# A change to a kernel

A Trainium2 kernel in raw Bass. Each change is traced through the code before it is run; then its result is given, and at the end why.

## The inputs

From the reference program:

~~~python
D_MODEL = 1024
BATCH = 1
SEQ = 512
DEPTH = 1
N_FOURIER_GROUPS = 4
FOURIER_GROUP_DIM = 128
FOURIER_WIDTH = N_FOURIER_GROUPS * FOURIER_GROUP_DIM
DIL_PATTERNS = ((128, 1), (512, 4), (2048, 16))
N_DIL_GROUPS = 3
HEADS_PER_DIL_GROUP = 4
DIL_HEAD_DIM = 64
DIL_HEADS = N_DIL_GROUPS * HEADS_PER_DIL_GROUP
DIL_WIDTH = DIL_HEADS * DIL_HEAD_DIM
DIL_OUT_WIDTH = HEADS_PER_DIL_GROUP * DIL_HEAD_DIM
MEM_LEN = 256
MEM_HEADS = 4
MEM_HEAD_DIM = 128
MEM_WIDTH = MEM_HEADS * MEM_HEAD_DIM
N_BRANCHES = 3
COL_A_END = FOURIER_WIDTH
COL_B_END = COL_A_END + 3 * DIL_WIDTH
COL_C_END = COL_B_END + MEM_WIDTH
COL_TOTAL = COL_C_END + N_BRANCHES * D_MODEL
REL_BUCKETS = 32
REL_MAX_DIST = 1024
PEER_HEADS = 8
PEER_KEYS = 128
PEER_EXPERTS = PEER_KEYS * PEER_KEYS
PEER_QUERY_DIM = 128
PEER_HALF = PEER_QUERY_DIM // 2
PEER_TOPK = 16
PEER_CHUNK = 128
ALPHA = (2.0 * DEPTH) ** 0.25
BETA = (8.0 * DEPTH) ** -0.25
LN_EPS = 1e-5
NEG_INF = -1e30
_drawn_inputs = setup_inputs
def setup_inputs(seed: int = 0) -> dict:
    key = jax.random.key(seed)
    ks = jax.random.split(key, 24)
    f32 = jnp.float32
    def nrm(k, shape, scale):
        return jax.random.normal(k, shape, f32) * scale
    return {
        "x": nrm(ks[0], (BATCH, SEQ, D_MODEL), 1.0),
        "mem": nrm(ks[1], (BATCH, MEM_LEN, D_MODEL), 1.0),
        "rel_bias": nrm(ks[2], (REL_BUCKETS, DIL_HEADS), 0.5),
        "ln0_g": 1.0 + nrm(ks[3], (D_MODEL,), 0.02),
        "ln0_b": nrm(ks[4], (D_MODEL,), 0.02),
        "w_in": nrm(ks[5], (DEPTH, D_MODEL, COL_TOTAL), D_MODEL ** -0.5),
        "b_in": nrm(ks[6], (DEPTH, COL_TOTAL), 0.02),
        "w_a": nrm(ks[7], (DEPTH, FOURIER_WIDTH, D_MODEL), FOURIER_WIDTH ** -0.5),
        "w_b": nrm(ks[8], (DEPTH, DIL_OUT_WIDTH, D_MODEL), DIL_OUT_WIDTH ** -0.5),
        "w_c": nrm(ks[9], (DEPTH, MEM_WIDTH, D_MODEL), MEM_WIDTH ** -0.5),
        "w_mem_kv": nrm(ks[10], (DEPTH, D_MODEL, 2 * MEM_WIDTH), D_MODEL ** -0.5),
        "w_o": nrm(ks[11], (DEPTH, D_MODEL, D_MODEL), BETA * D_MODEL ** -0.5),
        "ln1_g": 1.0 + nrm(ks[12], (DEPTH, D_MODEL), 0.02),
        "ln1_b": nrm(ks[13], (DEPTH, D_MODEL), 0.02),
        "w_pq": nrm(ks[14], (DEPTH, D_MODEL, PEER_HEADS * PEER_QUERY_DIM), D_MODEL ** -0.5),
        "sub_keys1": nrm(ks[15], (DEPTH, PEER_KEYS, PEER_HALF), PEER_HALF ** -0.5),
        "sub_keys2": nrm(ks[16], (DEPTH, PEER_KEYS, PEER_HALF), PEER_HALF ** -0.5),
        "u_tab": nrm(ks[17], (DEPTH, PEER_EXPERTS, D_MODEL), D_MODEL ** -0.5),
        "v_tab": nrm(ks[18], (DEPTH, PEER_EXPERTS, D_MODEL), BETA),
        "ln2_g": 1.0 + nrm(ks[19], (DEPTH, D_MODEL), 0.02),
        "ln2_b": nrm(ks[20], (DEPTH, D_MODEL), 0.02),
    }
def setup_inputs(seed=0):
    import zlib
    import numpy as np
    out = dict(_drawn_inputs(seed))
    spreads = {}
    factors = {'b_in': 3.191, 'ln2_g': 2.836, 'ln2_b': 2.949}
    for name, (base, spread) in spreads.items():
        noise = np.random.default_rng([zlib.crc32(name.encode()), seed]).standard_normal(out[name].shape)
        drawn = base * np.exp(spread * noise) if base else spread * noise
        out[name] = __import__('jax').numpy.asarray(drawn.astype(out[name].dtype))
    for name, factor in factors.items():
        out[name] = (out[name] * factor).astype(out[name].dtype)
    return out
~~~

## The kernel

This version passes the check below. Parts that the changes do not touch are left out, as marked.

~~~python
from contextlib import ExitStack
import math
import numpy as np
import concourse.bass as bass
from concourse import mybir
F32 = mybir.dt.float32
F32R = mybir.dt.float32r
F16 = mybir.dt.float16
U32 = mybir.dt.uint32
I32 = mybir.dt.int32
ALU = mybir.AluOpType
ACT = mybir.ActivationFunctionType
AX = mybir.AxisListType
P = 128
# ... lines 15 to 18 left out
GT = 2
GW = GT * P
DK = D // P
MEM = 256
CHUNK = 256
# ... lines 24 to 28 left out
HD = 64
# ... lines 30 to 35 left out
ALPHA = 2.0 ** 0.25
EPS = 1e-5
RSQRT_GUESS = float(0x5F3759DF)
HEADS = 8
TOPK = 16
KEYS = 128
# ... lines 42 to 44 left out
GATHER = (0, 1)
DENSE = (2, 3)
DN = len(DENSE) * HEADS
GN = len(GATHER) * HEADS
STEPS = DN + GN
ROWS = 5
TAB_RING = 3
KEY_ROWS = KEYS
CHUNKS = 2
CW = KEYS // CHUNKS
BT = 8
BATCHES = GW // BT
LAG = TOPK + 9
PAIRS_IN = GN * TOPK + LAG
TOP_AT = 6
GATE_UP = 2.0 ** 15
# ... lines 61 to 69 stand in the diff
ZA, QK, VV, QC, GA = range(0, 2), range(2, 8), range(8, 11), range(11, 13), range(13, 25)
SPLIT = list(QK) + list(QC)
PAIRS = TILES * DIL_HEADS
BRANCH_ORDER = [(2 * jj + i, b) for jj in range(DK // 2) for b in range(3) for i in range(2)]
BRANCH_AT = {key: n for n, key in enumerate(BRANCH_ORDER)}
SIGS = 4
# ... lines 76 to 83 left out
def x_pairs(c, b):
    return chunk_pairs(c) + X_PAIRS[c] * b // BATCHES
def v_pairs(c, i):
    return x_pairs(c, BATCHES) + V_PAIRS[c] * i // CW
class Units:
    def __init__(self):
        self.index, self.bank, self.reader, self.ordinal, self.before = {}, {}, {}, {}, {}
        self.emptied = {"act": 0, "dve": 0}
        self.owner = [None] * BANKS
        self.turn = 0
    def add(self, key, reader, bank=None, width=1):
        if bank is None:
            bank, self.turn = self.turn, (self.turn + 1) % BANKS
        self.before[key] = {self.owner[b] for b in range(bank, bank + width)} - {None}
        for b in range(bank, bank + width):
            self.owner[b] = key
        self.index[key], self.bank[key], self.reader[key] = len(self.index), bank, reader
        self.emptied[reader] += 1
        self.ordinal[key] = self.emptied[reader]
# ... lines 103 to 114 left out
def query_units(g):
# ... lines 116 to 120 left out
    return out + score_units(g, HEADS - 1)
def tail_units():
    first, second = gate_units(0), gate_units(1)
    return (first + out_units(0) + second[:EARLY_NEXT] + query_units(0) + second[EARLY_NEXT:] + out_units(1)
            + query_units(1))
def dense_units():
    out = []
    for e in range(CW):
# ... lines 129 to 136 stand in the diff
                out.append((("S", (c + 1) * CW + i), "act"))
    return out
def plan():
    u = Units()
# ... lines 141 to 172 left out
    for i in range(PAIRS + 1):
        if i + 1 < PAIRS:
            u.add(("S0", i + 1), "act", bank=2 * ((i + 1) % 2), width=2)
        if i == PAIRS:
            for n, (key, reader) in enumerate(tail[:EARLY_GATES]):
                u.add(key, reader, bank=n)
        if i >= 1:
            u.add(("O", i - 1), "dve", bank=6 + i % 2)
        if i < PAIRS:
            u.add(("T0", i), "act", bank=4)
            u.add(("T1", i), "dve", bank=5)
# ... lines 184 to 195 stand in the diff
def chunk_of(key):
    what, g = key[0:2]
    if what == "h1T":
        return None
# ... lines 200 to 206 left out
def chunk_plan():
# ... lines 208 to 217 left out
    for key, _ in tail_units():
# ... lines 219 to 223 left out
    for i, (key, last) in enumerate(c):
        slot = i % RING if i < late else (i - late) % LATE_RING
        loads[slot] = loads.get(slot, 0) + 1
        out.append((key, last, slot, held.get(slot), 16 * loads[slot]))
        held[slot] = last
    return out, late
def build(nc, x, mem, rel_bias, ln0_g, ln0_b, w_in, b_in, w_a, w_b, w_c, w_mem_kv, w_o,
          ln1_g, ln1_b, w_pq, sub_keys1, sub_keys2, u_tab, v_tab, ln2_g, ln2_b,
# ... lines 232 to 237 stand in the diff
    units, (chunks, late) = plan(), chunk_plan()
    chunk_at = {c[0]: c for c in chunks}
    ctx = ExitStack()
    with ctx:
        def sb(name, shape, dt=F32):
            return ctx.enter_context(nc.sbuf_tensor(name, shape, dt))
        def sem(name):
            return ctx.enter_context(nc.semaphore(name))
# ... lines 246 to 254 left out
        arena = sb("arena", [P, 186 * K])
        def at(kb, size):
            return arena[:, kb * K:(kb + size) * K]
# ... lines 258 to 264 left out
        part = at(84, 3).rearrange("p (b s) -> p b s", b=2)
        qT = at(61, 3).rearrange("p (b s) -> p b s", b=2)
        scores = [at(170, 16).rearrange("p (s k) -> p s k", s=GN), at(88, 16).rearrange("p (s k) -> p s k", s=DN)]
        u_ring = at(104, 4 * ROWS).rearrange("p (j d) -> p j d", j=ROWS)
        v_ring = at(124, 4 * ROWS).rearrange("p (j d) -> p j d", j=ROWS)
        ut_ring = at(144, 4 * TAB_RING).rearrange("p (j k e) -> p j k e", j=TAB_RING, k=DK)
        vt_ring = at(156, 4 * TAB_RING).rearrange("p (j d) -> p j d", j=TAB_RING)
        acts = at(40, 64).rearrange("p (e t) -> p e t", e=CW)
# ... lines 273 to 281 stand in the diff
        kT = at(138, 4).rearrange("p (t s) -> p t s", t=4)
        vm = at(142, 4).rearrange("p (m n) -> p m n", m=2)
        v_sb = at(94, 12).rearrange("p (r n) -> p r n", r=TILES)
        B0 = DIL_HEADS * TABLES * P
        bias = arena[:, 66 * K:66 * K + B0].rearrange("p (h j m) -> p h j m", h=DIL_HEADS, j=TABLES)
        prob = at(84, 8).rearrange("p (b k) -> p b k", b=2)
        probT = at(178, 8).rearrange("p (b j q) -> p b j q", b=2, j=8)
        zaT = at(66, 8).rearrange("p (g s) -> p g s", g=4)
# ... lines 290 to 298 left out
        h_back = u_ring[:, 0:GT, :]
# ... lines 300 to 303 left out
        early = sb("early", [P, 768 + 256 + 128 + 128 + 12])
# ... lines 305 to 319 left out
        iota_f, iota_u = sb("iota_f", [P, TOPK]), sb("iota_u", [P, TOPK], U32)
        iota_x = sb("iota_x", [P, KEYS, BT], F16)
        e12 = sb("e12", [P, 2, TOPK])
        keys_of = sb("keys_of", [P, 2, DN, TOPK])
        experts = sb("experts", [P, GN, TOPK], U32)
        neg_max = sb("neg_max", [P, STEPS])
        gate, gate_sum = sb("gate", [P, STEPS, TOPK]), sb("gate_sum", [P, STEPS])
# ... lines 327 to 336 stand in the diff
        gain_in, ln2_in = sem("gain_in"), sem("ln2_in")
        onehot_in, mask_in, chan_in, fourier_in = sem("onehot_in"), sem("mask_in"), sem("chan_in"), sem("fourier_in")
        beta_out, beta_copied, bias_in = sem("beta_out"), sem("beta_copied"), sem("bias_in")
        ring_in = [sem(f"ring_in{j}") for j in range(RING)]
        full = sem("psum_full")
        emptied = {"act": sem("act_emptied"), "dve": sem("dve_emptied")}
        consts = sem("consts")
        split_ready = sem("split_ready")
        h0_ready, h1_ready = sem("h0_ready"), sem("h1_ready")
        nm_ready, exp_ready, prob_ready = sem("nm_ready"), sem("exp_ready"), sem("prob_ready")
        dve_step = sem("dve_step")
        u_landed = [sem(f"u_landed{j}") for j in range(ROWS)]
        v_landed = [sem(f"v_landed{j}") for j in range(ROWS)]
        u_used, v_used = sem("u_used"), sem("v_used")
        ut_landed = [sem(f"ut_landed{j}") for j in range(TAB_RING)]
        vt_landed = [sem(f"vt_landed{j}") for j in range(TAB_RING)]
        vt_used = sem("vt_used")
# ... lines 354 to 361 stand in the diff
        def two_banks(key, lo, hi):
            b = units.bank[key]
            return ps[:, b:b + 2, :].rearrange("p a b -> p (a b)")[:, lo:hi]
        def wait_full(eng, key):
            eng.wait_ge(full, units.index[key] + 1)
        def wait_done(eng, key):
            eng.wait_ge(emptied[units.reader[key]], units.ordinal[key])
# ... lines 369 to 388 left out
        def _(sp):
            row = lambda a: a.rearrange("(a n) -> a n", a=1).broadcast_to([P, D])
            sp.dma_start(mem_sb, mem[0].rearrange("(m p) d -> p m d", p=P)).then_inc(mem_in, 16)
            def load(i):
                key, _, slot, before, _ = chunks[i]
                what, n = key[0:2]
                if before is not None:
                    wait_full(sp, before)
                dst = slot01[:, slot] if slot < 2 else slot23[:, slot - 2]
                cols = slice(n * CHUNK, (n + 1) * CHUNK)
# ... lines 399 to 402 left out
            for r in range(TILES):
                sp.dma_start(h[:, r, :], x_rows[r]).then_inc(x_in, 16)
            for i in range(1, 5):
                load(i)
            wait_full(sp, ("beta", 5))
            sp.dma_start(cos_t, c_cos.rearrange("(r p) s -> p r s", p=P)).then_inc(fourier_in, 16)
            sp.dma_start(sin_t, c_sin.rearrange("(r p) s -> p r s", p=P)).then_inc(fourier_in, 16)
            for i in range(5, 8):
                load(i)
            sp.wait_ge(beta_out, 16)
# ... lines 413 to 416 left out
            wait_full(sp, ("z", 2 * QK[-1] + 1))
            sp.wait_ge(beta_copied, 16)
# ... lines 419 to 424 left out
            wait_full(sp, ("Yo", 1, DK - 1, 2))
            def u_table(e):
                if e >= TAB_RING:
                    wait_full(sp, ("S", e - TAB_RING))
                sp.dma_start(ut_ring[:, e % TAB_RING], u_cols[e]).then_inc(ut_landed[e % TAB_RING], 16)
            def v_table(e):
                if e >= TAB_RING:
                    sp.wait_ge(vt_used, e - TAB_RING + 1)
                sp.dma_start(vt_ring[:, e % TAB_RING, :], v_tab[0, e * KEYS:(e + 1) * KEYS, :]
                             ).then_inc(vt_landed[e % TAB_RING], 16)
            for e in range(TAB_RING):
                u_table(e)
            sp.wait_ge(h1_ready, TILES)
            sp.dma_start(h_kept.rearrange("p (r d) -> p r d", r=GT), h[:, GT:TILES, :]).then_inc(h_out, 16)
# ... lines 439 to 452 stand in the diff
            for n, t in enumerate(GATHER):
                sp.wait_ge(out_ready, n + 1)
                sp.dma_start(out_rows[t], h[:, t, :]).then_inc(out_stored, 16)
            for n, t in enumerate(DENSE):
                sp.wait_ge(out_ready, GT + n + 1)
                sp.dma_start(out_rows[t], h_back[:, n, :]).then_inc(out_stored, 16)
            sp.wait_ge(out_stored, 16 * TILES)
        @block.gpsimd
        def _(pool):
# ... lines 462 to 464 left out
            nc.gpsimd.iota(iota_w, [[1, KEYS], [0, BT]], base=0, channel_multiplier=0).then_inc(consts, 1)
# ... lines 466 to 469 left out
            nc.gpsimd.tensor_copy(iota_x[:], iota_w).then_inc(consts, 1)
# ... lines 471 to 477 left out
            pool.dma_start(gains[:, 0, :], row(ln0_g).broadcast_to([P, D])).then_inc(gain_in, 16)
            pool.dma_start(gains[:, 1, :], row(ln0_b).broadcast_to([P, D])).then_inc(gain_in, 16)
            pool.dma_start(chan, c_chan).then_inc(chan_in, 16)
            v_lo = VV[0] * CHUNK
            pool.dma_start(v_bias, row(b_in[0, v_lo:v_lo + 768]).broadcast_to([P, 768])).then_inc(chan_in, 16)
# ... lines 483 to 485 left out
            pool.dma_start(gains[:, 0, :], row(ln1_g[0]).broadcast_to([P, D])).then_inc(gain_in, 16)
            pool.dma_start(gains[:, 1, :], row(ln1_b[0]).broadcast_to([P, D])).then_inc(gain_in, 16)
# ... lines 488 to 511 left out
        def _(pe):
# ... lines 513 to 519 left out
            def mm(dst, lhsT, rhs, start, stop):
                return nc.tensor.matmul(dst, lhsT, rhs, start=start, stop=stop, skip_group_check=True)
            def product(key, dst, pairs):
                begin(key)
                for n, (lhsT, rhs) in enumerate(pairs):
                    last = mm(dst, lhsT, rhs, n == 0, n == len(pairs) - 1)
                last.then_inc(full, 1)
            def transposes(key, srcs):
                begin(key)
                for n, src in enumerate(srcs):
                    last = nc.tensor.transpose(bank(key, n * P, (n + 1) * P), src, ident[:])
                last.then_inc(full, 1)
# ... lines 532 to 570 left out
            for r in range(TILES):
                for gg in range(2):
                    key = ("PQ", r, gg)
                    begin(key)
                    for g in range(2):
                        last = mm(bank(key, g * 256, (g + 1) * 256), zaT[:, 2 * gg + g, r * P:(r + 1) * P], chan,
                                  True, True)
                    last.then_inc(full, 1)
            wait_done(pe, ("PQ", TILES - 1, 1))
            pe.wait_ge(fourier_in, 32)
            for g in range(4):
                key = ("Y", g)
                begin(key)
                for lo, table, part_of in ((0, cos_t, pq[:, :, g, 0:P]), (EVEN, sin_t, pq[:, :, g, P:2 * P])):
                    for r in range(TILES):
                        last = mm(bank(key, lo, lo + table.shape[2]), part_of[:, r, :], table[:, r, :],
                                  r == 0, r == TILES - 1)
                last.then_inc(full, 1)
            def project_split(n):
                pe.wait_ge(split_ready, 2 * (1 + SPLIT.index(n // 2) + 1))
                high, _, low = split_chunk(n // 2)
                cols = slice((n % 2) * P, (n % 2 + 1) * P)
# ... lines 593 to 600 left out
            def raw_scores(i):
# ... lines 602 to 604 left out
                rows = slice(HD * (hd % 2), HD * (hd % 2) + HD)
                toks = slice(r * P, (r + 1) * P)
                mm(two_banks(key, 768, 1024), zT[:, 12 + hd, toks], kT[:, hd, :], True, True)
                mm(two_banks(key, 0, 512), zT[rows, hd // 2, toks], zT[rows, 6 + hd // 2, :], True, True)
                for g in (1, 2):
                    last = mm(two_banks(key, 384 + 128 * g, 512 + 128 * g), zT[rows, 2 * g + hd // 2, toks],
                              zT[rows, 6 + 2 * g + hd // 2, toks], True, True)
                last.then_inc(full, 1)
            def attended(i):
# ... lines 614 to 622 left out
                for m in range(2):
                    last = mm(bank(key, P, 2 * P), vm[:, m, hd * P:(hd + 1) * P], probT[:, i % 2, 6 + m, :],
                              m == 0, m == 1)
                last.then_inc(full, 1)
            def tail_unit(key):
# ... lines 628 to 657 left out
                elif what == "SC":
# ... lines 659 to 661 left out
                    for i, tile in enumerate(score_tiles(g)[half]):
                        r = tile - GROUPS[g][0]
                        last = mm(bank(key, i * 2 * KEYS, (i + 1) * 2 * KEYS), query(g, n)[:, r * P:(r + 1) * P],
                                  KK[:], True, True)
                    last.then_inc(full, 1)
# ... lines 667 to 693 left out
            wait_done(pe, ("O", PAIRS - 1))
            for key, _ in tail[EARLY_GATES:]:
                tail_unit(key)
            def table_dots(e):
# ... lines 698 to 716 stand in the diff
                        last = mm(y_ps[:, r, half * 512:(half + 1) * 512],
                                  acts[:, e % CW, r * P:(r + 1) * P],
                                  vt_ring[:, e % TAB_RING, half * 512:(half + 1) * 512], e == 0, e == KEYS - 1)
                last.then_inc(vt_used, 1)
            for e in range(CW):
                table_dots(e)
# ... lines 723 to 734 stand in the diff
                        table_dots((c + 1) * CW + i)
        @block.scalar
        def _(sca):
            done = emptied["act"]
            def take(key, dst, src, func=ACT.Copy, **kw):
                wait_full(sca, key)
                nc.scalar.activation(dst, src, func, **kw).then_inc(done, 1)
# ... lines 742 to 750 left out
            wait_done(sca, ("bT",))
            wait_done(sca, ("beta", 5))
# ... lines 753 to 760 left out
            def exps(i):
                sca.wait_ge(nm_ready, i + 1)
                if i >= 2:
                    wait_full(sca, ("T1", i - 2))
# ... lines 765 to 767 left out
                nc.scalar.activation(prob[:, i % 2, 768:1024], two_banks(key, 768, 1024), ACT.Exp, scale=SCALE_C,
                                     bias=nm[:, i % 2, 1:2], accum_out=sums[:, i % 2, 1:2]).then_inc(done, 1)
            exps(0)
            for i in range(PAIRS):
                if i + 1 < PAIRS:
                    exps(i + 1)
                if i >= 2:
                    wait_full(sca, ("O", i - 2))
                take(("T0", i), probT[:, i % 2, 0:4, :], quads(bank(("T0", i))))
            def tail_unit(key):
                what, g = key[0:2]
                if what == "G":
                    j, b = key[2:]
                    at_n = BRANCH_AT[j, b]
                    if at_n >= SIGS or g >= 1:
                        wait_done(sca, ("Yo", g - (at_n < SIGS)) + BRANCH_ORDER[at_n - SIGS])
# ... lines 784 to 788 left out
                elif what == "Q":
                    n = key[2]
                    if n >= 2:
                        wait_full(sca, score_units(g, n - 2)[-1][0])
                    elif g >= 1:
                        wait_full(sca, score_units(g - 1, HEADS - 2 + n)[-1][0])
# ... lines 795 to 802 left out
            def gates_of(s):
                sca.wait_ge(best_ready, s + 1)
                nc.scalar.activation(gate[:, s, :], best[:, s, :], ACT.Exp, bias=neg_max[:, s:s + 1],
                                     accum_out=gate_sum[:, s:s + 1]).then_inc(gate_ready, 1)
            def activate(s):
                sca.wait_ge(u_used, (s + 1) * TOPK)
                nc.scalar.activation(act[:, s % 2, :], dots[:, s % 2, :], ACT.Gelu).then_inc(act_ready, 1)
            def after_pairs(lo, hi):
                for p in range(lo, hi):
                    s, k = divmod(p, TOPK)
                    if k == TOPK - 1 and s < GN:
                        activate(s)
                    if k == TOP_AT and s + 2 < GN:
                        gates_of(s + 2)
            def table_acts(e):
# ... lines 818 to 823 stand in the diff
                    tail_unit(key)
                elif key[1] == 1:
                    if n == FIRST_TOPS:
                        for s in range(2):
                            gates_of(s)
                    if n >= FIRST_TOPS + 2:
                        after_pairs(tail_pairs(n - 3), tail_pairs(n - 2))
                    n += 1
            after_pairs(tail_pairs(n - 3), TAIL_PAIRS)
            top_pairs = lambda e: TAIL_PAIRS + min(TOP_PAIRS, e * TOP_PAIRS // 36)
            rest_pairs = lambda e: top_pairs(CW) + REST_PAIRS * max(0, e - 34) // (CW - 34)
            for e in range(CW):
                if e == EXP_AT:
                    sca.wait_ge(logits_ready, 1)
                    nc.scalar.activation(gate[:, GN:STEPS, :], gate[:, GN:STEPS, :], ACT.Exp).then_inc(exps_ready, 1)
                table_acts(e)
# ... lines 840 to 853 stand in the diff
            class Chain:
                def __init__(self, base):
                    self.base, self.n = base, 0
                def value(self):
                    return self.base + self.n
                def add(self, *ins):
                    for x in ins:
                        x.then_inc(dve_step, 1)
                        self.n += 1
                def wait(self):
                    dve.wait_ge(dve_step, self.value())
                def link(self, *ins):
                    self.add(*ins)
                    self.wait()
# ... lines 868 to 902 left out
            nc.vector.tensor_copy(KK[HD:P, P:2 * P], bank(("KK",), 0, P)[HD:P]).then_inc(done, 1)
            dve.wait_ge(mask_in, 16)
            for b in range(6):
# ... lines 906 to 908 left out
                nc.vector.scalar_tensor_tensor(out=beta[:, lo:hi], in0=bank(key, 0, hi - lo)[0:DIL_HEADS],
                                               scalar=1.0 / SCALE_B, in1=mask[:, lo:hi], op0=ALU.mult,
                                               op1=ALU.add).then_inc(done, 1)
            def split(x, high, low):
                c.link(nc.vector.tensor_copy(high, x))
                nc.vector.tensor_tensor(low, x, high.bitcast(F32), ALU.subtract).then_inc(split_ready, 1)
            def split_weights(n):
# ... lines 916 to 919 left out
                high, whole, low = split_chunk(n)
                for i in range(2):
                    rows = slice(4 * i, 4 * i + 4)
# ... lines 923 to 926 left out
            for r in range(TILES):
                for gg in range(2):
                    key = ("PQ", r, gg)
                    wait_full(dve, key)
                    nc.vector.tensor_copy(pq[:, r, 2 * gg:2 * gg + 2, :], bank(key).rearrange("p (g c) -> p g c", g=2)
                                          ).then_inc(done, 1)
            dve.wait_ge(beta_out, 16)
            half = P // 2
            for g in range(4):
# ... lines 936 to 945 left out
                nc.vector.tensor_copy(tile_of(0)[:, 0:P:half], bank(key, ODD, EVEN)).then_inc(done, 1)
# ... lines 947 to 968 left out
            def normalise(i):
# ... lines 970 to 974 left out
                nc.vector.tensor_scalar(prob[:, i % 2, 768:1024], prob[:, i % 2, 768:1024], rinv[:, i % 2, 1:2],
                                        None, ALU.mult).then_inc(prob_ready, 1)
            def take_attended(i):
# ... lines 978 to 980 left out
                rows = slice(HD * (hd % 2), HD * (hd % 2) + HD)
                nc.vector.tensor_copy(attended_of(r)[rows, 4 + hd // 2, :], bank(key, 0, P)[rows])
                nc.vector.tensor_copy(attended_of(r)[:, 6 + hd, :], bank(key, P, 2 * P)).then_inc(done, 1)
# ... lines 984 to 986 left out
            for b in range(3):
                for r in range(TILES):
                    key = ("v", b, r)
                    wait_full(dve, key)
                    nc.vector.tensor_tensor(v_sb[:, r, b * CHUNK:(b + 1) * CHUNK], bank(key, 0, CHUNK),
                                            v_bias[:, b * CHUNK:(b + 1) * CHUNK], ALU.add).then_inc(done, 1)
                if b == 0:
                    normalise(0)
            for i in range(PAIRS + 1):
# ... lines 996 to 1001 left out
                if i < PAIRS:
# ... lines 1003 to 1005 left out
                    nc.vector.tensor_copy(probT[:, i % 2, 4:8, :], quads(bank(("T1", i)))).then_inc(done, 1)
            def tail_unit(key):
                what, g = key[0:2]
                wait_full(dve, key)
                if what == "Yo":
# ... lines 1011 to 1013 left out
                    into, gated = merged[:, j, 0:m], part[:, n % 2, 0:m]
                    if b == 0:
                        nc.vector.tensor_tensor(into, sig[:, n % SIGS, 0:m], bank(key, 0, m), ALU.mult
                                                ).then_inc(done, 1)
                    else:
                        c.link(nc.vector.tensor_tensor(gated, sig[:, n % SIGS, 0:m], bank(key, 0, m), ALU.mult))
                        wait_done(dve, ("Yo", g, j, b - 1))
                        nc.vector.tensor_tensor(into, into, gated, ALU.add).then_inc(done, 1)
                elif what == "WO":
                    n, r = key[2:]
                    tile = GROUPS[g][r]
                    cols = slice(n * CHUNK, (n + 1) * CHUNK)
                    nc.vector.scalar_tensor_tensor(out=h[:, tile, cols], in0=h[:, tile, cols], scalar=ALPHA,
                                                   in1=bank(key, 0, CHUNK), op0=ALU.mult, op1=ALU.add
                                                   ).then_inc(done, 1)
                elif what == "ET":
                    r = key[1]
                    cols = slice(r * P, (r + 1) * P)
# ... lines 1032 to 1039 stand in the diff
                layer_norm(h_tile, list(GROUPS[g]), c, gain_in, 64, h1_ready)
            def top_halves(s):
                if s < GN:
                    wait_done(dve, ("SC", s // HEADS, s % HEADS, s // HEADS))
                else:
                    wait_done(dve, ("SC", 1, s % HEADS, 0))
                half = lambda t, x: t[:, x * KEYS:(x + 1) * KEYS]
                for r in range(2):
                    lo, hi = 8 * r, 8 * r + 8
                    src = score_of(s) if r == 0 else s12b
                    c.link(*[nc.vector.max(v12[:, x, lo:hi], half(src, x)) for x in range(2)])
                    c.add(*[nc.vector.max_index(i12[:, x, lo:hi], v12[:, x, lo:hi], half(src, x)) for x in range(2)])
                    if r == 0:
                        c.add(*[nc.vector.match_replace(half(s12b, x), v12[:, x, lo:hi], half(src, x), LOWEST)
                                for x in range(2)])
                    c.wait()
            def top_pairs(s):
                c.link(nc.vector.tensor_tensor(cand, v12[:, 0, :].unsqueeze(2).broadcast_to([P, TOPK, TOPK]),
                                               v12[:, 1, :].unsqueeze(1).broadcast_to([P, TOPK, TOPK]), ALU.add))
                flat = lambda t: t.rearrange("p a b -> p (a b)")
                for r in range(2):
                    lo, hi = 8 * r, 8 * r + 8
                    src = flat(cand if r == 0 else candb)
                    c.link(nc.vector.max(best[:, s, lo:hi], src))
                    c.add(nc.vector.max_index(pos[:, lo:hi], best[:, s, lo:hi], src))
                    if r == 0:
                        c.add(nc.vector.match_replace(flat(candb), best[:, s, lo:hi], src, LOWEST))
                    c.wait()
                if s < GN:
                    nc.vector.tensor_scalar(neg_max[:, s:s + 1], best[:, s, 0:1], -1.0, None, ALU.mult
                                            ).then_inc(best_ready, 1)
                c.link(nc.vector.tensor_scalar(ab[:, 0, :], pos[:], 4, None, ALU.logical_shift_right),
                       nc.vector.tensor_scalar(ab[:, 1, :], pos[:], TOPK - 1, None, ALU.bitwise_and))
                c.link(nc.vector.tensor_tensor(
                    pick.rearrange("p x k a -> p (x k) a"),
                    ab[:].rearrange("p x k -> p (x k)").unsqueeze(2).broadcast_to([P, 2 * TOPK, TOPK]),
                    iota_f[:].unsqueeze(1).broadcast_to([P, 2 * TOPK, TOPK]), ALU.is_equal))
                c.link(nc.vector.tensor_tensor(
                    pick, pick, i12[:].unsqueeze(2).broadcast_to([P, 2, TOPK, TOPK]), ALU.mult))
                if s >= GN:
                    c.add(nc.vector.tensor_reduce(keys_of[:, :, s - GN, :], pick, AX.X, ALU.add))
                else:
                    c.link(nc.vector.tensor_reduce(e12[:], pick, AX.X, ALU.add))
                    nc.vector.scalar_tensor_tensor(out=experts[:, s, :], in0=e12[:, 0, :], scalar=float(KEYS),
                                                   in1=e12[:, 1, :], op0=ALU.mult, op1=ALU.add
                                                   ).then_inc(expert_ready, 1)
            def logits():
                mine = slice(GN, STEPS)
                c.wait()
                nc.vector.tensor_tensor(gate[:, mine, :], best[:, mine, :],
                                        best[:, mine, 0:1].broadcast_to([P, DN, TOPK]), ALU.subtract
                                        ).then_inc(logits_ready, 1)
            def shares():
                mine = slice(GN, STEPS)
                dve.wait_ge(exps_ready, 1)
                c.link(nc.vector.tensor_reduce(gate_sum[:, mine], gate[:, mine, :], AX.X, ALU.add))
                c.link(nc.vector.reciprocal(gate_inv[:, mine], gate_sum[:, mine]))
# ... lines 1097 to 1119 stand in the diff
                    dve.wait_ge(act_ready, s - 1)
                dve.wait_ge(u_landed[n % ROWS], landed_at(n))
                row = u_ring[:, n % ROWS, :]
                nc.vector.tensor_tensor_reduce(row, row, h[:, GATHER[s // HEADS], :], 1.0, 0.0, ALU.mult, ALU.add,
                                               dots[:, s % 2, k:k + 1]).then_inc(u_used, 1)
# ... lines 1125 to 1131 left out
            def weigh(s, k):
# ... lines 1133 to 1136 left out
                if n % (HEADS * TOPK) == 0:
                    nc.vector.tensor_scalar(y_acc, row, by, None, ALU.mult).then_inc(v_used, 1)
# ... lines 1139 to 1142 left out
            def gathered_norm(i):
                t = GATHER[i]
                dve.wait_ge(v_used, (i + 1) * HEADS * TOPK)
# ... lines 1146 to 1149 left out
            def pairs(lo, hi):
                for p in range(lo, hi):
                    s, k = divmod(p, TOPK)
                    if s < GN:
                        dot(s, k)
                    n = p - LAG
                    if n == 0:
                        wait_full(dve, ("SC", 0, HEADS - 1, 0))
                    if n >= 0:
                        if n % TOPK == 0:
                            coefficient(n // TOPK)
                        weigh(*divmod(n, TOPK))
                    if s + 2 < GN:
                        if k == TOP_AT:
                            top_halves(s + 2)
# ... lines 1165 to 1179 stand in the diff
            first_norm(0)
            for n, key in enumerate([key for key in dve_tail if key[1] == 1]):
                tail_unit(key)
                if FIRST_TOPS - 4 < n <= FIRST_TOPS:
                    half = n - (FIRST_TOPS - 3)
                    (top_pairs if half % 2 else top_halves)(half // 2)
                pairs(tail_pairs(n - 1) if n else 0, tail_pairs(n))
            first_norm(1)
            for i in range(DN):
                top_halves(GN + i)
                top_pairs(GN + i)
                pairs(TAIL_PAIRS + TOP_PAIRS * i // DN, TAIL_PAIRS + TOP_PAIRS * (i + 1) // DN)
            logits()
            at = TAIL_PAIRS + TOP_PAIRS
            pairs(at, chunk_pairs(0))
# ... lines 1195 to 1214 stand in the diff
    n = np.abs(rel)
    nf = np.maximum(n, 1).astype(np.float32)
    large = exact + (np.log(nf / exact) / np.float32(math.log(1024 / exact)) * (half - exact)).astype(np.int32)
    return np.where(rel > 0, half, 0) + np.where(n < exact, n, np.minimum(large, half - 1))
# ... lines 1219 to 1265 left out
~~~

## The check

Each version is built for the chip and then run in the instruction-level simulator with its race detector on. The run must end, and the outputs must be finite and agree with the reference within bounds. A version can fail by a data race, a semaphore race, a deadlock, NaN or inf, wrong values, a read of memory that it has not written, or a refusal by the build. The simulator fills memory that was never written with NaN and refuses most reads of bytes that still belong to an earlier tile.

## Change 1, to the kernel above

~~~diff
--- before.py
+++ after.py
@@ -61,9 +61,12 @@
 ACT_LAG = 2
 YO_PAIRS, TAIL_PAIRS = 36, 40
 TOP_PAIRS = 8
-REST_PAIRS = 42
-X_PAIRS = (4, 4)
-V_PAIRS = (118, PAIRS_IN - TAIL_PAIRS - TOP_PAIRS - REST_PAIRS - sum(X_PAIRS) - 118)
+REST_PAIRS = 34
+X_PAIRS = (4, 0)
+V_PAIRS = (108, PAIRS_IN - TAIL_PAIRS - TOP_PAIRS - REST_PAIRS - sum(X_PAIRS) - 108)
+KEPT = 2 * BT
+GRP = 8
+GATED_LAG = 4
 FIRST_TOPS = 6
 YO_UNITS = 24
 HELD, EXP_AT = 48, 40
@@ -129,8 +132,8 @@
         out.append((("S", e), "act"))
         if e == CW - 4:
             out += [(("ET", r), "dve") for r in range(GT)]
+    out += [(("X", b), "dve") for b in range(BATCHES)]
     for c in range(CHUNKS):
-        out += [(("X", c, b), "dve") for b in range(BATCHES)]
         for i in range(CW):
             out.append((("V", c * CW + i), None))
             if c + 1 < CHUNKS:
@@ -184,12 +187,11 @@
     u.turn = EARLY_GATES
     for key, reader in tail[EARLY_GATES:]:
         u.add(key, reader)
-    u.before["y"] = {u.owner[b] for b in range(2, 6)} - {None}
     for key, reader in dense_units():
         if key[0] == "S":
             u.add(key, reader, bank=key[1] % 2)
         elif key[0] == "X":
-            u.add(key, reader, bank=6 + key[2] % 2)
+            u.add(key, reader, bank=2 + 2 * (key[1] % 3), width=2)
         elif key[0] == "ET":
             u.add(key, reader, bank=6 + key[1])
     return u
@@ -232,6 +234,7 @@
           c_onehot, c_mask, c_chan, c_cos, c_sin, u_cols, out):
     beta_dram = nc.dram_tensor("beta_rows", [DIL_HEADS * TABLES, DELTAS], F32).ap()
     beta_copies = nc.dram_tensor("beta_copies", [DIL_HEADS * TABLES, P, DELTAS], F32).ap()
+    gates_kept = nc.dram_tensor("gates_kept", [GW // KEPT, P, CW, KEPT], F32).ap()
     h_kept = nc.dram_tensor("h_kept", [P, GT * D], F32).ap()
     tile_rows = lambda t: t[0].rearrange("(m r) d -> r m d", r=TILES)
     x_rows, out_rows = tile_rows(x), tile_rows(out)
@@ -273,9 +276,10 @@
         y_acc = hT[:, :, 0:P]
         onehots = arena[:, 8 * K:16 * K].bitcast(F16)
         hot2 = onehots[:, 0:2 * BT * KEYS].rearrange("p (b e t) -> p b e t", b=2, t=BT)
-        hot1 = onehots[:, 2 * BT * KEYS:2 * BT * KEYS + BT * CW].rearrange("p (e t) -> p e t", t=BT)
-        hot_at = 2 * BT * KEYS + BT * CW
-        hotg_0 = onehots[:, hot_at:hot_at + 2 * BT * CW].rearrange("p (i e t) -> p i e t", i=2, t=BT)
+        hotg = [t.rearrange("p (i e t) -> p i e t", i=2, t=BT)
+                for t in (onehots[:, 2 * BT * KEYS:4 * BT * KEYS], vt_ring[:, TAB_RING - 1, :].bitcast(F16))]
+        kept = at(170, 8).rearrange("p (j e t) -> p j e t", j=2, t=KEPT)
+        gates_back = [t.rearrange("p (q e t) -> p q e t", e=GRP, t=KEPT) for t in (at(8, 8), at(170, 8))]
         slot23 = at(162, 16).rearrange("p (s k n) -> p s k n", s=2, k=DK)
         o_1 = at(146, 15).rearrange("p (k s) -> p k s", k=10)
         zT = at(106, 32).rearrange("p (t s) -> p t s", t=16)
@@ -327,10 +331,11 @@
         gate_inv = sb("gate_inv", [P, STEPS])
         dots, act, coef = sb("dots", [P, 2, TOPK]), sb("act", [P, 2, TOPK]), sb("coef", [P, 2, TOPK])
         keyT = sb("keyT", [P, 2, GW], F16)
-        gateT = at(168, 2).bitcast(F16)[:, 0:2 * GW].rearrange("p (i t) -> p i t", i=2)
+        gateT = at(168, 2).bitcast(F16)[:, 0:GW]
         scaled = early[:, 256:512].rearrange("p (i t) -> p i t", i=2)
-        hotg_1 = sb("hotg_1", [P, 2, CW, BT], F16)
-        hotg = [hotg_0, hotg_1[:]]
+        hot1_0 = sb("hot1_0", [P, KEYS, BT], F16)
+        hot1 = [hot1_0[:], early[:, 768:1280].bitcast(F16).rearrange("p (e t) -> p e t", t=BT)]
+        low = at(168, 2)[:, GW:2 * GW]
         ps = ctx.enter_context(nc.psum_tensor("ps", [P, BANKS, 512], F32))
         y_ps = ps[:, 2:6, :].rearrange("p (r a) b -> p r (a b)", r=GT)
         x_in, mem_in, small_in = sem("x_in"), sem("mem_in"), sem("small_in")
@@ -354,8 +359,11 @@
         expert_ready, best_ready, gate_ready = sem("expert_ready"), sem("best_ready"), sem("gate_ready")
         logits_ready, exps_ready = sem("logits_ready"), sem("exps_ready")
         shares_ready, hot_ready = sem("shares_ready"), sem("hot_ready")
+        hot1_ready, low_ready = sem("hot1_ready"), sem("low_ready")
         act_ready = sem("act_ready")
-        h_out, h_in = sem("h_out"), sem("h_in")
+        spilled, gates_out = sem("spilled"), [sem(f"gates_out{j}") for j in range(2)]
+        gates_landed, regated = [sem(f"gates_landed{j}") for j in range(2)], sem("regated")
+        h_out, h_in, h_scaled = sem("h_out"), sem("h_in"), sem("h_scaled")
         out_ready, out_stored = sem("out_ready"), sem("out_stored")
         def bank(key, lo=0, hi=512):
             return ps[:, units.bank[key], lo:hi]
@@ -439,14 +447,31 @@
             sp.dma_start(gains[:, 0, :], row(ln2_g[0])).then_inc(ln2_in, 16)
             sp.dma_start(gains[:, 1, :], row(ln2_b[0])).then_inc(ln2_in, 16)
             wait_full(sp, ("Q", 1, HEADS - 1))
-            for e in range(TAB_RING):
+            for e in range(TAB_RING - 1):
                 v_table(e)
             for e in range(TAB_RING, CW + TAB_RING):
                 u_table(e)
+            for q in range(GW // KEPT):
+                sp.wait_ge(spilled, (q + 1) * KEPT // BT)
+                sp.dma_start(gates_kept[q], kept[:, q % 2]).then_inc(gates_out[q % 2], 16)
+            wait_full(sp, ("X", BATCHES - 1))
+            v_table(TAB_RING - 1)
+            def gates_in(j):
+                if j >= 2:
+                    sp.wait_ge(regated, j - 1)
+                sp.dma_start(gates_back[j % 2].rearrange("p q e t -> p q (e t)"),
+                             gates_kept[:, :, j * GRP:(j + 1) * GRP, :].rearrange("q p e t -> p q (e t)")
+                             ).then_inc(gates_landed[j % 2], 16)
+            for j in range(2):
+                sp.wait_ge(gates_out[j], 16 * (GW // KEPT // 2))
             for e in range(TAB_RING, KEYS):
                 v_table(e)
                 if CW + e < KEYS:
                     u_table(CW + e)
+                if e < 2 + TAB_RING:
+                    gates_in(e - TAB_RING)
+                elif e % GRP == GRP - 1 and 2 * GRP < e < CW + 2:
+                    gates_in(e // GRP)
             sp.wait_ge(u_used, GN * TOPK)
             sp.wait_ge(h_out, 16)
             sp.dma_start(h_back, h_kept.rearrange("p (r d) -> p r d", r=GT)).then_inc(h_in, 16)
@@ -698,19 +723,24 @@
                 key = ("S", e)
                 pe.wait_ge(ut_landed[e % TAB_RING], 16 * (e // TAB_RING + 1))
                 product(key, bank(key, 0, GW), [(ut_ring[:, e % TAB_RING, k, :], hT[:, k, GW:2 * GW]) for k in range(DK)])
-            def scatter(c, b):
-                key = ("X", c, b)
-                n = c * BATCHES + b
-                pe.wait_ge(hot_ready, n + 1)
+            def scatter(b):
+                key = ("X", b)
+                pe.wait_ge(hot_ready, b + 1)
+                pe.wait_ge(low_ready, b + 1)
                 begin(key)
+                if b >= 3:
+                    pe.wait_ge(spilled, b - 2)
                 for t in range(BT):
+                    into = ps[:, units.bank[key] + t // 4, t % 4:4 * KEYS:4]
                     for i in range(2):
-                        last = mm(bank(key)[:, t:BT * CW:BT], hot2[:, n % 2, :, t], hotg[n % 2][:, i, :, t],
-                                  i == 0, i == 1)
+                        last = mm(into, hot2[:, b % 2, :, t], hotg[b % 2][:, i, :, t], i == 0, i == 1)
                 last.then_inc(full, 1)
             def table_sums(e):
-                if e % CW == 0:
-                    wait_done(pe, ("X", e // CW, BATCHES - 1))
+                if e == 0:
+                    wait_done(pe, ("X", BATCHES - 1))
+                    pe.wait_ge(spilled, BATCHES)
+                if e >= CW and e % GRP == 0:
+                    pe.wait_ge(regated, (e - CW) // GRP + 1)
                 pe.wait_ge(vt_landed[e % TAB_RING], 16 * (e // TAB_RING + 1))
                 for r in range(GT):
                     for half in range(2):
@@ -723,12 +753,9 @@
                 if e == CW - 4:
                     for r in range(GT):
                         tail_unit(("ET", r))
+            for b in range(BATCHES):
+                scatter(b)
             for c in range(CHUNKS):
-                for b in range(BATCHES):
-                    scatter(c, b)
-                if c == 0:
-                    for key in sorted(units.before["y"], key=lambda k: units.index[k]):
-                        wait_done(pe, key)
                 for i in range(CW):
                     table_sums(c * CW + i)
                     if c + 1 < CHUNKS:
@@ -818,6 +845,23 @@
                 if e >= CW:
                     sca.wait_ge(vt_used, e - CW + 1)
                 take(("S", e), acts[:, e % CW, :], bank(("S", e), 0, GW), ACT.Gelu)
+            def low_parts(b):
+                if b >= 2:
+                    wait_full(sca, ("X", b - 2))
+                sca.wait_ge(hot1_ready, b + 1)
+                for t in range(BT):
+                    last = nc.scalar.activation(hotg[b % 2][:, 1, :, t], hot1[b % 2][:, :, t], ACT.Copy,
+                                                scale=low[:, b * BT + t:b * BT + t + 1])
+                last.then_inc(low_ready, 1)
+            def spill(b):
+                key, (q, i) = ("X", b), divmod(b, KEPT // BT)
+                wait_done(sca, key)
+                if q >= 2:
+                    sca.wait_ge(gates_out[q % 2], 16 * (q // 2))
+                bk = units.bank[key]
+                nc.scalar.activation(kept[:, q % 2, :, i * BT:(i + 1) * BT].rearrange("p e (k t) -> p k e t", k=2),
+                                     ps[:, bk:bk + 2, 4 * CW:8 * CW].rearrange("p k (e t) -> p k e t", t=4),
+                                     ACT.Copy).then_inc(spilled, 1)
             tail, n = tail_units(), 0
             for key, reader in tail:
                 if reader == "act":
@@ -840,14 +884,20 @@
                 after_pairs(top_pairs(e), top_pairs(e + 1))
                 after_pairs(rest_pairs(e), rest_pairs(e + 1))
             after_pairs(rest_pairs(CW), chunk_pairs(0))
+            low_parts(0)
+            for b in range(BATCHES):
+                if b + 1 < BATCHES:
+                    low_parts(b + 1)
+                spill(b)
+                after_pairs(x_pairs(0, b), x_pairs(0, b + 1))
             for c in range(CHUNKS):
-                for b in range(BATCHES):
-                    after_pairs(x_pairs(c, b), x_pairs(c, b + 1))
                 for i in range(CW):
                     if c + 1 < CHUNKS:
                         table_acts((c + 1) * CW + i)
                     after_pairs(v_pairs(c, max(0, i - ACT_LAG)), v_pairs(c, max(0, i + 1 - ACT_LAG)))
                 after_pairs(v_pairs(c, CW - ACT_LAG), v_pairs(c, CW))
+            sca.wait_ge(h_in, 16)
+            nc.scalar.activation(h_back, h_back, ACT.Copy, scale=ALPHA).then_inc(h_scaled, 1)
         @block.vector
         def _(dve):
             done = emptied["dve"]
@@ -1032,8 +1082,8 @@
                     for x in range(2):
                         nc.vector.tensor_copy(keyT[:, x, cols], bank(key, x * P, (x + 1) * P))
                     c.link(nc.vector.tensor_scalar(scaled[:, r, :], bank(key, 2 * P, 3 * P), GATE_UP, None, ALU.mult))
-                    c.link(nc.vector.tensor_copy(gateT[:, 0, cols], scaled[:, r, :]))
-                    nc.vector.tensor_tensor(gateT[:, 1, cols], scaled[:, r, :], gateT[:, 0, cols], ALU.subtract
+                    c.link(nc.vector.tensor_copy(gateT[:, cols], scaled[:, r, :]))
+                    nc.vector.tensor_tensor(low[:, cols], scaled[:, r, :], gateT[:, cols], ALU.subtract
                                             ).then_inc(done, 1)
             def first_norm(g):
                 wait_done(dve, ("WO", g, 3, len(GROUPS[g]) - 1))
@@ -1097,23 +1147,20 @@
                 nc.vector.tensor_tensor(gate[:, mine, :], gate[:, mine, :],
                                         gate_inv[:, mine].unsqueeze(2).broadcast_to([P, DN, TOPK]), ALU.mult
                                         ).then_inc(shares_ready, 1)
-            def one_hots(k, b):
-                n = k * BATCHES + b
-                if n >= 2:
-                    wait_full(dve, ("X", (n - 2) // BATCHES, (n - 2) % BATCHES))
-                elif n == 0:
+            def one_hots(b):
+                if b >= 2:
+                    wait_full(dve, ("X", b - 2))
+                elif b == 0:
                     wait_done(dve, ("ET", GT - 1))
                     dve.wait_ge(h_out, 16)
-                if n >= 1:
-                    dve.wait_ge(hot_ready, n)
+                if b >= 2:
+                    dve.wait_ge(low_ready, b - 1)
                 toks = slice(b * BT, (b + 1) * BT)
-                rows = slice(k * CW, (k + 1) * CW)
-                wide = lambda t, m: t[:, toks].unsqueeze(1).broadcast_to([P, m, BT])
-                c.link(nc.vector.tensor_tensor(hot1, iota_x[:, rows, :], wide(keyT[:, 0, :], CW), ALU.is_equal))
-                nc.vector.tensor_tensor(hot2[:, n % 2], iota_x[:], wide(keyT[:, 1, :], KEYS), ALU.is_equal)
-                nc.vector.tensor_tensor(
-                    hotg[n % 2], hot1.unsqueeze(1).broadcast_to([P, 2, CW, BT]),
-                    gateT[:, :, toks].unsqueeze(2).broadcast_to([P, 2, CW, BT]), ALU.mult).then_inc(hot_ready, 1)
+                wide = lambda t: t[:, toks].unsqueeze(1).broadcast_to([P, KEYS, BT])
+                nc.vector.tensor_tensor(hot1[b % 2], iota_x[:], wide(keyT[:, 0, :]), ALU.is_equal).then_inc(hot1_ready, 1)
+                nc.vector.tensor_tensor(hot2[:, b % 2], iota_x[:], wide(keyT[:, 1, :]), ALU.is_equal)
+                dve.wait_ge(hot1_ready, b + 1)
+                nc.vector.tensor_tensor(hotg[b % 2][:, 0], hot1[b % 2], wide(gateT), ALU.mult).then_inc(hot_ready, 1)
             def dot(s, k):
                 n = s * TOPK + k
                 if k == 0 and s >= 2:
@@ -1165,15 +1212,20 @@
                             top_pairs(s + 2)
                     if n + 1 == HEADS * TOPK:
                         gathered_norm(0)
-            def take_spread(k, b):
-                key = ("X", k, b)
+            def take_spread(b):
+                key = ("X", b)
                 wait_full(dve, key)
                 if b == 0:
-                    wait_done(dve, ("S", k * CW + CW - 1))
-                mine = acts[:, :, b * BT:(b + 1) * BT]
-                nc.vector.scalar_tensor_tensor(out=mine, in0=bank(key).rearrange("p (e t) -> p e t", t=BT),
-                                               scalar=1.0 / GATE_UP, in1=mine, op0=ALU.mult, op1=ALU.mult
-                                        ).then_inc(done, 1)
+                    wait_done(dve, ("S", CW - 1))
+                mine = acts[:, :, b * BT:(b + 1) * BT].rearrange("p e (k t) -> p k e t", k=2)
+                bk = units.bank[key]
+                nc.vector.tensor_tensor(mine, ps[:, bk:bk + 2, 0:4 * CW].rearrange("p k (e t) -> p k e t", t=4),
+                                        mine, ALU.mult).then_inc(done, 1)
+            def regate(j):
+                wait_done(dve, ("S", CW + (j + 1) * GRP - 1))
+                dve.wait_ge(gates_landed[j % 2], 16 * (j // 2 + 1))
+                mine = acts[:, j * GRP:(j + 1) * GRP, :].rearrange("p e (q t) -> p q e t", t=KEPT)
+                nc.vector.tensor_tensor(mine, mine, gates_back[j % 2], ALU.mult).then_inc(regated, 1)
             dve_tail = [key for key, reader in tail_units() if reader == "dve"]
             for key in [key for key in dve_tail if key[1] == 0]:
                 tail_unit(key)
@@ -1195,20 +1247,24 @@
             shares()
             for r in range(GT):
                 tail_unit(("ET", r))
-            for k in range(CHUNKS):
-                one_hots(k, 0)
-                for b in range(BATCHES):
-                    if b + 1 < BATCHES:
-                        one_hots(k, b + 1)
-                    take_spread(k, b)
-                    pairs(x_pairs(k, b), x_pairs(k, b + 1))
-                pairs(v_pairs(k, 0), v_pairs(k, CW))
+            one_hots(0)
+            for b in range(BATCHES):
+                if b + 1 < BATCHES:
+                    one_hots(b + 1)
+                take_spread(b)
+                pairs(x_pairs(0, b), x_pairs(0, b + 1))
+            for i in range(CW + GATED_LAG):
+                if i < CW:
+                    pairs(v_pairs(0, i), v_pairs(0, i + 1))
+                if i >= GRP - 1 + GATED_LAG and (i - GATED_LAG) % GRP == GRP - 1:
+                    regate((i - GATED_LAG) // GRP)
+            pairs(v_pairs(1, 0), v_pairs(1, CW))
             gathered_norm(1)
             dve.wait_ge(vt_used, KEYS)
-            dve.wait_ge(h_in, 16)
+            dve.wait_ge(h_scaled, 1)
             for r in range(GT):
-                c.link(nc.vector.scalar_tensor_tensor(out=h_back[:, r, :], in0=h_back[:, r, :], scalar=ALPHA,
-                                                      in1=y_ps[:, r, :], op0=ALU.mult, op1=ALU.add))
+                c.link(nc.vector.scalar_tensor_tensor(out=h_back[:, r, :], in0=y_ps[:, r, :], scalar=1.0 / GATE_UP,
+                                                      in1=h_back[:, r, :], op0=ALU.mult, op1=ALU.add))
             layer_norm(lambda r: h_back[:, r - GT, :], list(DENSE), c, ln2_in, 32, out_ready)
 def t5_bucket(rel):
     half, exact = BUCKETS // 2, BUCKETS // 4
~~~

### Trace

1. Hunks in order.
 - Constants: REST_PAIRS 34, X_PAIRS (4, 0), V_PAIRS (108, rest); new KEPT, GRP and GATED_LAG.
 - `dense_units`: one pass of 32 X units instead of two.
 - `plan`: X in two banks at 2, 4 or 6; the "y" entry goes.
 - New DRAM `gates_kept`.
 - Arena: `hotg` on onehots and on slot 2 of `vt_ring`; `kept` at(170, 8); `gates_back` at(8, 8) and at(170, 8).
 - `gateT`, `low`, `hot1`; semaphores hot1_ready, low_ready, spilled, gates_out, gates_landed, regated, h_scaled.
 - SP: spill stores, reloads, late v_table(2).
 - PE: `scatter`, `table_sums`.
 - ACT: `low_parts`, `spill`, h scaling.
 - DVE: ET, `one_hots`, `take_spread`, `regate`, final sum.

2. Sizes. `at(kb, size)` counts KiB, so K is 256 floats. onehots is 8 KiB = 4096 halves: hot2 takes 0:2048 and hotg[0] takes 2048:4096, needing 2*128*8 = 2048. hotg[1] is 1024 floats = 2048 halves. kept is 2*64*16 = 2048 floats = 8 KiB. One gates_back is 16*8*16 = 2048 floats. low takes floats 256:512 of at(168, 2), and gateT takes the first 128 floats. hot1[1] takes 768:1280 of early's 1292. All fit. The earlier views of early's columns 768 on are defined in unprinted lines.

3. PSUM. X b owns banks 2+2*(b%3) and the next: b=0 has 2,3; b=1 has 4,5; b=2 has 6,7; b=3 has 2,3 again. Could scatter(3) write over what ACT still reads? `begin` covers the DVE reader, and `pe.wait_ge(spilled, b - 2)` needs 1, which is spill(0). At b=31 it needs 29, which is spill(28), the last owner of its banks. `spill` itself waits for take_spread(b), so DVE and ACT do not read one bank together. The S units use banks 0 and 1. Each t uses one bank, since `units.bank[key] + t // 4` selects it, and the columns are t%4 with step 4 over 512: 128 columns. The two matmuls for one t are adjacent. The next t's start clears bits over the bank but not data, which the Trainium skill's PSUM page states, and finished columns are not accumulated again. y at e=0 waits for the last X and spilled 32. This closes.

4. One-hot ring. one_hots(2) overwrites hot1[0] after low_ready 1, so low_parts(0) is done; hot2[0] and hotg[0] wait for X 0. low_parts(2) waits for X 0 and hot1_ready 3. DVE's own hotg product waits for hot1_ready b+1, its own earlier write. ACT writes the low half of hotg and DVE the high half; PE waits for both counters. Deadlock check at b=0: DVE runs one_hots(0), one_hots(1), take_spread(0); one_hots(1) has no low_ready wait; ACT runs low_parts(0), low_parts(1), spill(0). one_hots(2) needs low_ready 1 and X 0, both ahead. Closed.

5. v ring slot 2 (164 to 168 KiB) is hotg[1]. SP loads slots 0 and 1 early and v_table(2) only after full of X 31. That wait also covers every PE read of hotg[1]. Closed.

6. DRAM trip. q=0 waits spilled 2, q=15 waits spilled 32. Reuse of kept[0] at q=2 needs gates_out[0] 16; at q=14, 16*7 = 112. Each semaphore has one store in flight, because the next q with that parity is issued only after spills that waited for the previous store. Reloads wait for 16*8 = 128 on both. Closed for ordering among kept, gates_out and gates_back.

7. Who else owns 170 to 178 KiB? `scores[0]` is at(170, 16) with GN = 16 entries of 256 floats, 1 KiB each, exactly filling 170 to 186. kept and gates_back[1] cover half of these, eight entries. When are the scores read last? `top_halves(s)` reads `score_of(s)`, and inside `pairs` it runs at `k == TOP_AT` as top_halves(s+2), TOP_AT being 6. The tail calls run top_halves(0) and (1) only, for half = 0 and 2. Then p=6 gives entry 2, p=22 gives 3, p=38 gives 4, p=54 gives 5, p=70 gives 6, p=86 gives 7, and so on to p=214 for 15.

8. Where is p=86 in the new schedule? chunk_pairs(0) = 40+8+34 = 82, agreeing with the V_PAIRS sum and with ACT's rest_pairs(CW). x_pairs(0, 32) = 82+4 = 86, so the X phase runs p=82 to 85. Before the first spill only entries 0 to 6 have been read. p=86 is in the first trip of the V loop, `pairs(v_pairs(0, 0), v_pairs(0, 1))` = 86 to 86. With the old REST_PAIRS of 42 that phase began at 90.

9. Does the unprinted `score_of` matter? The GATHER scores fill 16 entries and kept covers 8 of them. Seven have been consumed at the start of the spills, so under any placement of one entry each, at least one unread entry is covered. With the plain order it is entry 7, 177 to 178 KiB, the tail of kept[:, 1] (e = 48 to 63). spill(2) writes it first.

10. Is anything ordering these accesses? The last writer is spill(31): q=15, i=1, kept[:, 1], tokens 8 to 15 of every e, so it touches the entry. It starts after take_spread(31). DVE, after take_spread(31), runs p=85 and p=86. dot(5, 6) waits only on u_landed; the act_ready wait is at k=0, which is p=80. coefficient is entered at n%16 == 0, and n = 86-25 = 61 is not such a trip. weigh waits concern rows. No printed DVE wait names spilled, and one_hots(31) waited only for low_ready 30, which reaches spill(28). So top_halves(7) reads while ACT's spill(31) may write. SP's gates_in(1) into gates_back[1] is unordered with it too.

11. Besides the missing order, the data are gone: spills 2 onwards have put gate values over the scores of head 7, whose top keys choose the experts. Those values would be finite, so a run that got past the race would give wrong values.

12. The rest. regate(j) waits for S up to 64+8j+7 and the landed count; PE waits regated before e = 64+8j. The reload of at(8, 8) follows all X units. The 2^15 factor stays in acts and is divided out by `1.0 / GATE_UP` at the end, for both halves. h_scaled is waited on before the final sum. No fault here.

13. The forecast: the reads of the remaining head-7 scores collide with the spill area on every schedule, as an access pair that no semaphore orders, ahead of any output comparison. A data race ranks first, with wrong values behind it.

Verdict before the run: it fails with a data race (chance of passing: 7 in 100).

### Result

The version failed with a data race.

~~~text
RaceCondition: Single-core race (core 0)
READ(arena) without proper synchronization with prior op WRITE(arena) which is Activation instruction #549, but this READ is only synchronized with Activation instructions through #548.
Prior Instruction I-8879 : ACT Activation wait:S[gates_out1]>=112 out=[dt.float32@arena_set+44544:[[47616, 128], [4, 2], [16, 64], [1, 4]]] in=[dt.float32@ps_set+1280:[[4096, 128], [512, 2], [1, 256]], 0, 1, 0] func=ActivationFunctionType.Copy  update:S[spilled]++1
Current Instruction I-11514 : DVE Max wait:S[act_emptied]>=119 out=[dt.float32@v12_set:[[32, 128], [1, 8]]] in=[dt.float32@arena_set+45312:[[47616, 128], [1, 128]]]  update:S[dve_step]++1
~~~

## Trying a fix

Steps 8 to 10 found this: offset 45312 is 177 KiB, score entry 7, read by top_halves(7) at p=86. The write at 44544 starts at token 0, so it is spill(30). REST_PAIRS 34 moved p=86 behind the spills; that read must precede them.

~~~diff
--- before.py
+++ after.py
@@ -62,5 +62,5 @@
 YO_PAIRS, TAIL_PAIRS = 36, 40
 TOP_PAIRS = 8
-REST_PAIRS = 34
+REST_PAIRS = 42
 X_PAIRS = (4, 0)
 V_PAIRS = (108, PAIRS_IN - TAIL_PAIRS - TOP_PAIRS - REST_PAIRS - sum(X_PAIRS) - 108)
~~~

chunk_pairs(0) becomes 90, so p=86 precedes take_spread(0), and every spill waits for that. The X phase covers p=90 to 93; p=102 reads entry 8, likely at 178 KiB, beyond kept and gates_back[1]. V_PAIRS becomes (108, 79), total still 281. ACT uses the same counts, and its waits stay behind DVE's progress. The left-out score_of and earlier views of early, or a fault hidden behind this race, are the remaining risks. Chance of passing: 82 in 100.

The patched version passed the check.

The run confirms that `REST_PAIRS = 42` removes the race and that no further fault fails the check; the patched version was not run on a chip. It cures the fault: entry 7 is read before any spill. It gives up the change's shift of eight pairs out of the stretch before the X phase. By the printed sum, 39 would already put p=86 ahead of that phase, but no run tried it. The entry-8 position was a guess at left-out lines.

## Why change 1 failed

A buffer's last read must precede its reuse, and program order on DVE supplies this for entry 7 only if the pacing constants put that read before `take_spread(2)`, because spill(2) is the first to write there. `wait_done(sca, key)` in `spill` then orders the writes behind it. Before the change the X phase began at p = 90, and no printed line laid a gate buffer over the scores.

A chip would be harmed too: spill(2) is ordered before p = 86 and already replaces part of entry 7 with gates.

The trace in hindsight. Steps 7, 8 and 10 decided it: the overlap, p = 86 for entry 7, and no wait on `spilled`.

Step 10 is false in "low_ready 30, which reaches spill(28)": ACT issues `low_parts(29)` before spill(28), so that wait reaches only spill(27). The stronger link, left out there, is the full wait for X 31. Its scatter needs low_ready 32, which covers ACT through `low_parts(31)`, hence spill(29). Unordered are spill(30), which the message names, and spill(31).

Step 9's doubt about the unprinted `score_of` is settled for entry 7 by the read at 177 KiB. The finite wrong values of step 11, and the clash with `gates_in(1)` in step 10, were not reached by the failing run. The patched version has neither for entry 7.

To carry over. When a new buffer lies over an old one in interleaved work, compute the iteration of the last read of the shared bytes and check that it is ordered before the first new write to them. Repeat this whenever the layout or a pacing constant changes.
